# A change to a kernel

A Trainium2 kernel in Tile for eight cores. Each change is traced through the code before it is run; then its result is given, and at the end why.

## The inputs

From the reference program:

~~~python
D_MODEL = 1024
BATCH = 1
SEQ = 1024
DEPTH = 2
HEAD_DIM = 64
N_HEADS = D_MODEL // HEAD_DIM
N_HEADS_A = N_HEADS // 2
N_HEADS_B = N_HEADS - N_HEADS_A
N_HEADS_C = N_HEADS
IDX_HEADS = 16
IDX_DIM = 64
TOPK_MAX = 256
DIL_PATTERNS = ((128, 1), (512, 4), (2048, 16))
Q_BLOCK = 128
D_FF = 2816
CONV_WIDTH = 3
P_DIM = 256
ROPE_THETA = 10000.0
EPS = 1e-6
N_EVEN = (DEPTH + 1) // 2
N_ODD = DEPTH // 2
EVEN_SPLITS = (N_HEADS_A * HEAD_DIM,) * 3 + (N_HEADS_A,) + (N_HEADS_B * HEAD_DIM,) * 3 + (IDX_HEADS * IDX_DIM, IDX_DIM, IDX_HEADS)
WIN_EVEN = int(sum(EVEN_SPLITS))
WIN_ODD = 3 * N_HEADS_C * HEAD_DIM
kernel_name = "fox_dsa_dilated_hybrid_trunk"
_drawn_inputs = setup_float32
def setup_float32(seed: int = 0) -> dict:
    key = jax.random.key(0)
    ks = jax.random.split(key, 24)
    f32 = jnp.float32
    nrm = lambda k, shape, sc: jax.random.normal(k, shape, f32) * sc
    gain = lambda k, shape: 1.0 + 0.05 * jax.random.normal(k, shape, f32)
    return {
        "x": nrm(ks[0], (BATCH, SEQ, D_MODEL), 1.0),
        "p": nrm(ks[1], (DEPTH, BATCH, SEQ, P_DIM), 1.0),
        "norm_mix": gain(ks[2], (DEPTH, D_MODEL)),
        "w_in_even": nrm(ks[3], (N_EVEN, D_MODEL, WIN_EVEN), D_MODEL ** -0.5),
        "b_forget": 3.0 + 0.5 * jax.random.normal(ks[4], (N_EVEN, N_HEADS_A), f32),
        "q_norm_a": gain(ks[5], (N_EVEN, HEAD_DIM)),
        "k_norm_a": gain(ks[6], (N_EVEN, HEAD_DIM)),
        "q_norm_b": gain(ks[7], (N_EVEN, HEAD_DIM)),
        "k_norm_b": gain(ks[8], (N_EVEN, HEAD_DIM)),
        "w_in_odd": nrm(ks[9], (N_ODD, D_MODEL, WIN_ODD), D_MODEL ** -0.5),
        "q_norm_c": gain(ks[10], (N_ODD, HEAD_DIM)),
        "k_norm_c": gain(ks[11], (N_ODD, HEAD_DIM)),
        "w_out": nrm(ks[12], (DEPTH, D_MODEL, D_MODEL), 0.5 * D_MODEL ** -0.5),
        "norm_ffn": gain(ks[13], (DEPTH, D_MODEL)),
        "w_gate": nrm(ks[14], (DEPTH, D_MODEL, D_FF), D_MODEL ** -0.5),
        "w_up": nrm(ks[15], (DEPTH, D_MODEL, D_FF), D_MODEL ** -0.5),
        "conv_w": nrm(ks[16], (DEPTH, CONV_WIDTH, D_FF), CONV_WIDTH ** -0.5),
        "conv_b": nrm(ks[17], (DEPTH, D_FF), 0.02),
        "w_down": nrm(ks[18], (DEPTH, D_FF, D_MODEL), 0.5 * D_FF ** -0.5),
        "norm_ple": gain(ks[19], (DEPTH, D_MODEL)),
        "w_ple_gate": nrm(ks[20], (DEPTH, D_MODEL, D_MODEL), D_MODEL ** -0.5),
        "w_ple_proj": nrm(ks[21], (DEPTH, P_DIM, D_MODEL), 0.5 * P_DIM ** -0.5),
    }
def setup_float32(seed=0):
    import zlib
    import numpy as np
    out = dict(_drawn_inputs(seed))
    spreads = {}
    factors = {'norm_mix': 4.154,
     'q_norm_a': 8.0,
     'k_norm_a': 8.0,
     'q_norm_b': 8.0,
     'k_norm_b': 8.0,
     'q_norm_c': 8.0,
     'k_norm_c': 8.0,
     'conv_b': 6.852,
     'norm_ple': 8.0}
    for name, (base, spread) in spreads.items():
        noise = np.random.default_rng([zlib.crc32(name.encode()), seed]).standard_normal(out[name].shape)
        drawn = base * np.exp(spread * noise) if base else spread * noise
        out[name] = __import__('jax').numpy.asarray(drawn.astype(out[name].dtype))
    for name, factor in factors.items():
        out[name] = (out[name] * factor).astype(out[name].dtype)
    return out
def setup_inputs():
    return {k: jnp.asarray(v).astype(jnp.bfloat16) for k, v in setup_float32(0).items()}
~~~

## The kernel

This version passes the check below. Parts that the changes do not touch are left out, as marked.

~~~python
import numpy as np
import ml_dtypes
import concourse.bass as bass
from concourse import mybir
F32 = mybir.dt.float32
BF = mybir.dt.bfloat16
F16 = mybir.dt.float16
A = mybir.ActivationFunctionType
OP = mybir.AluOpType
AX = mybir.AxisListType
GROUPS = [list(range(8))]
# ... lines 12 to 19 stand in the diff
    p = np.arange(128)
    inv = 10000.0 ** (-np.arange(32, dtype=np.float64) / 32)
    pos = (np.arange(8)[None, :] * 128 + p[:, None]).astype(np.float64)
    ang = pos[:, :, None] * inv[None, None, :]
    cos2 = np.concatenate([np.cos(ang), np.cos(ang)], -1)
    sin2 = np.concatenate([-np.sin(ang), np.sin(ang)], -1)
    cs = np.concatenate([cos2, sin2], -1).astype(np.float32)
    bf = ml_dtypes.bfloat16
    eye = np.eye(128)
    cm = np.where(p[None, :] <= p[:, None], 0.0, NEG)
    j = np.arange(1024)
# ... lines 31 to 33 left out
    mq = np.where(mult(d) > 0, 0.0, NEG)
    mt = mult(j[None, :] - p[:, None])
    cbf = np.concatenate([eye, cm, mq, mt], 1).astype(bf)
    jj = np.arange(1920)
    cw = np.where(jj[None, :] - 896 <= p[:, None], 0.0, NEG).astype(bf)
    tri = (p[:, None] <= p[None, :]) * 1.0
# ... lines 40 to 46 stand in the diff
    nc = tc.nc
    pid = nc.partition_id()
    V, S, G, T = nc.vector, nc.scalar, nc.gpsimd, nc.tensor
    csn, cbfn, cwn, c32n, eye16n = _tables()
    import contextlib
    ctx = contextlib.ExitStack()
    with ctx:
        const = ctx.enter_context(tc.sbuf_pool(name="const", bufs=1))
        ring = ctx.enter_context(tc.sbuf_pool(name="ring", bufs=11))
        act = ctx.enter_context(tc.sbuf_pool(name="act", bufs=1))
        misc = ctx.enter_context(tc.sbuf_pool(name="misc", bufs=1))
        small = ctx.enter_context(tc.sbuf_pool(name="small", bufs=2))
        ps = ctx.enter_context(tc.psum_pool(name="ps", bufs=1))
        def psS(name="S"):
            return ps.tile([128, 1024], F32, name=name, tag="S", bufs=2)
# ... lines 62 to 68 stand in the diff
            chain.append(ins_)
        cbf = const.tile([128, 256], BF, name="cbf")
        tb_bf = nc.inline_tensor(cbfn, name="tb_bf")
        nc.scalar.dma_start(out=cbf[:], in_=tb_bf[:, 0:256])
        identb = cbf[:, 0:128]
        cm = cbf[:, 128:256]
        xown = act.tile([128, 1024], BF, name="xown", offset=104576)
        nc.sync.dma_start(out=xown[:], in_=ins["x"][0, bass.ds(pid * 128, 128), :])
        v1 = misc.tile([92, 128], BF, name="v1")
        nc.scalar.dma_start(out=v1[0:16, :], in_=ins["norm_mix"].rearrange("l (k p) -> (l k) p", p=128))
        w_e = ins["w_in_even"][0].rearrange("(k p) n -> p k n", p=128)
        wqi = act.tile([128, 8, 1104], BF, name="wqi", offset=16384)
        for k in range(0, 8, 2):
            nc.sync.dma_start(out=wqi[:, k:k + 2, :], in_=w_e[:, k:k + 2, 3080:4184])
        cso = const.tile([128, 128], F32, name="cso")
        tb_cs = nc.inline_tensor(csn, name="tb_cs")
        nc.scalar.dma_start(out=cso[:], in_=tb_cs[:, bass.ds(pid * 128, 128)])
        id16 = const.tile([128, 128], F16, name="id16")
        tb_id = nc.inline_tensor(eye16n, name="tb_id")
# ... lines 88 to 104 stand in the diff
        load(wh[:, :, 256:264], w_e[:, :, 1536:1544])
        for i, off in enumerate((1024, 2568)):
            load(wh[:, :, 264 + i * 64:328 + i * 64], w_e[:, :, bass.ds(pid * 64 + off, 64)])
        gains = const.tile([128, 6, 64], BF, name="gains")
        for i, n in enumerate(("q_norm_a", "k_norm_a", "q_norm_b", "k_norm_b", "q_norm_c", "k_norm_c")):
# ... lines 110 to 120 stand in the diff
        v2 = []
        for l in range(2):
            v = misc.tile([66, 128], BF, name=f"v2_{l}")
            load(v[:], ins["conv_w"][l].rearrange("j (c p) -> (j c) p", p=128))
            v2.append(v)
        ptok = misc.tile([128, 2, 256], BF, name="ptok")
        phalo = misc.tile([4, 256], BF, name="phalo")
        for l in range(2):
            load(ptok[:, l, :], ins["p"][l, 0, bass.ds(pid * 128, 128), :])
        load(phalo[:], ins["p"][0, 0].rearrange("(b r) d -> b r d", b=8)[bass.ds((pid + 7) & 7, 1), 124:128, :].rearrange("a r d -> (a r) d"))
        def wtile(src, shape, name, offset=None):
            if offset is None:
                t = ring.tile([128, 8 * 384], BF, name=name, tag="w")
            else:
                t = act.tile([128, 8 * 384], BF, name=name, offset=offset)
            n = 1
# ... lines 137 to 143 stand in the diff
            out = []
            for i, c in enumerate(range(0, total, 384)):
                w = min(384, total - c)
                out.append((lambda c=c, w=w, i=i: wtile(r[:, :, c:c + w], [128, 8, w], f"{name}{i}")))
            return out
        def load_layer(l):
            if l == 0:
                wo = []
                for i, c in enumerate(range(0, 1024, 384)):
                    w = min(384, 1024 - c)
# ... lines 154 to 160 stand in the diff
            wg = cols(ins["w_gate"][l], 2816, f"wg{l}")
            wu = cols(ins["w_up"][l], 2816, f"wu{l}")
            g, u = [], []
            for a, b in zip(wg, wu):
                g.append(a())
                u.append(b())
            rd = ins["w_down"][l].rearrange("(m p) n -> p m n", p=128)
            wd = [wtile(rd[:, m:min(m + 3, 22), :], [128, min(3, 22 - m), 1024], f"wd{l}{m}") for m in range(0, 22, 3)]
            wp = [f() for f in cols(ins["w_ple_gate"][l], 1024, f"wp{l}")]
            wpp = wtile(ins["w_ple_proj"][l].rearrange("(k p) n -> p k n", p=128), [128, 2, 1024], f"wpp{l}")
            return wo, g, u, wd, wp, wpp
        L0w = load_layer(0)
        win1 = [f() for f in cols(ins["w_in_odd"][0], 3072, "wi1")]
# ... lines 174 to 176 left out
        gmix = const.tile([128, 8], F32, name="gmix")
        onesb = const.tile([128, 128], BF, name="onesb")
        V.memset(onesb[:], 1.0)
# ... lines 180 to 187 left out
            return vec[:, o:o + 1]
        def rsqrt_into(out, in_, scale):
            S.activation(out, in_, A.Ln, bias=bias_eps[0:out.shape[0], :], scale=scale)
            S.activation(out, out, A.Exp, scale=-0.5)
        pv = psB((128, 128), BF, name="pvec")
        T.transpose(pv[:, 0:8], v1[0:8, :], identb[0:8, 0:8])
        V.tensor_copy(gmix[:], pv[:, 0:8])
        junk = act.tile([128, 1024], BF, name="junk", offset=77056)
        sso = const.tile([128, 1], F32, name="sso")
        S.activation(junk[:], xown[:], A.Square, accum_out=sso[:])
        rso = const.tile([128, 2], F32, name="rso")
        rsqrt_into(rso[:, 0:1], sso[:], 1.0 / 1024)
        V.tensor_scalar(rso[:, 1:2], rso[:, 0:1], 0.125, None, OP.mult)
        xo = misc.tile([128, 8, 132], F32, name="xo")
        hoh = act.tile([128, 2, 8, 128], F16, name="hoh", offset=62720)
        px = psB((128, 1024), BF, name="pxo")
        for k in range(8):
            T.transpose(px[:, k * 128:k * 128 + 128], xown[:, k * 128:k * 128 + 128], identb)
        pxv = px[:].rearrange("p (k t) -> p k t", k=8)
        ho32 = act.tile([128, 8, 128], F32, name="ho32", offset=34048)
        for c in range(2):
            sl = slice(c * 4, c * 4 + 4)
# ... lines 210 to 222 stand in the diff
            eng.tensor_tensor(out, src, ct, OP.mult)
            eng.tensor_tensor(out, out, tmp, OP.add)
        pk = psB(name="pki")
        pqs = [psB(name="pqi") for _ in range(2)]
        for k in range(8):
            for hl in range(2):
                fl = dict(start=k == 0 and hl == 0, stop=k == 7 and hl == 1)
                T.matmul(pk[:, 0:80], hoh[:, hl, k, :], wqi[:, k, 1024:1104], **fl)
                for c in range(2):
                    T.matmul(pqs[c][:], hoh[:, hl, k, :], wqi[:, k, c * 512:c * 512 + 512], **fl)
# ... lines 233 to 242 left out
        pt = psB((128, 256), F16, name="ptk")
# ... lines 244 to 249 left out
        with tc.collective(replica_groups=GROUPS, shared_outs=[kiall[:], rstd[:]], sems=1) as cc:
            (rs,) = cc.sems
            inc = cc.remote_dma_broadcast_einops(rstd[:], rso[:, 0:1], remote_sem=rs, repeat="R p f -> S p R f")
            inc += cc.remote_dma_broadcast_einops(kiall[:], kst[:], remote_sem=rs, repeat="R p f -> S p R f")
            cc.wait_inc(rs, inc, acquire=[kiall[:], rstd[:]])
        wi = const.tile([128, 16], F32, name="wi")
        V.tensor_scalar(wi[:], pk[:, 64:80], rso[:, 0:1], 0.25, OP.mult, OP.mult)
# ... lines 257 to 259 left out
        qs = act.tile([128, 16, 2, 64], F16, name="qs", offset=58624)
        QT = act.tile([128, 16, 128], F16, name="QT", offset=104576)
        qsf = qs[:].rearrange("p h a d -> p h (a d)")
        ctq = cso[:, 0:64].unsqueeze(1).to_broadcast([128, 4, 64])
        stq = cso[:, 64:128].unsqueeze(1).to_broadcast([128, 4, 64])
# ... lines 265 to 271 stand in the diff
            pt = psB((128, 512), F16, name="ptq")
# ... lines 273 to 279 stand in the diff
                o = lg[:, c * 512:c * 512 + 512]
                T.matmul(o, QT[:, h, :], kiall[:, c * 4:c * 4 + 4, 0:128], start=True, stop=False)
# ... lines 282 to 329 stand in the diff
        pps, hfs = {}, {}
        def prep_a(t):
            pp = pps[t] = psB(name="php")
            for k in range(8):
                lhs = xT[:, k, t * 128:t * 128 + 128]
                T.matmul(pp[:, 0:392], lhs, whi[:, k, :], start=k == 0, stop=False)
                T.matmul(pp[:, 0:264], lhs, wlo[:, k, :], start=False, stop=k == 7)
        def prep_b(t):
# ... lines 338 to 419 stand in the diff
        S.activation(fe[:], fe[:], A.Ln, bias=1.0)
        lf = const.tile([128, 8], F32, name="lf")
        V.scalar_tensor_tensor(lf[:], ff[:], 0.0, fe[:], OP.min, OP.subtract)
        pc = psB(name="pc")
        T.matmul(pc[:, 0:8], tri, lf[:], start=True, stop=True)
        T.matmul(pc[:, 8:16], ones32, lf[:], start=True, stop=True)
# ... lines 426 to 428 left out
        cneg = const.tile([128, 8], F32, name="cneg")
        V.tensor_tensor_scan(inc8[:], ones32[:, 0:8], cc_[:, 8:16], 0.0, OP.mult, OP.add)
        V.tensor_tensor(inc8[:], inc8[:], cc_[:, 8:16], OP.subtract)
        V.tensor_tensor(inc8[:], inc8[:], cc_[:, 0:8], OP.add)
        V.tensor_scalar(cneg[:], inc8[:], -1.0, None, OP.mult)
        V.tensor_scalar(inc8[:], inc8[:], -1.0 / 64, None, OP.mult)
        cpt = const.tile([128, 8, 4], F16, name="cpt")
        for i in range(3):
            V.tensor_copy(cpt[:, :, i], inc8[:])
            if i < 2:
                V.tensor_tensor(inc8[:], inc8[:], cpt[:, :, i], OP.subtract)
        c64 = const.tile([3, 128], F16, name="c64")
        G.memset(c64[:], 64.0)
        cT = misc.tile([3, 1024], F16, name="cT")
        pt = psB((128, 1024), F16, name="ptc")
# ... lines 444 to 456 stand in the diff
                        e = min(W, c + 512)
                        T.matmul(s[:, c:e], Sl(qb * 128, qb * 128 + 128), Sr(c, e), start=True, stop=False)
                        if not fox:
                            T.matmul(s[:, c:e], identb, mask(qb)[:, c:e], start=False, stop=True)
                        else:
                            T.matmul(s[:, c:e], c64[:], cT[:, c:e], start=False, stop=e < W)
                            if e == W:
# ... lines 464 to 501 stand in the diff
            with tc.collective(replica_groups=GROUPS, shared_outs=[dst], sems=1) as cc:
                (rs,) = cc.sems
                inc = cc.remote_dma_broadcast_einops(dst, src, remote_sem=rs, rearrange="R p S f -> S p R f")
                cc.wait_inc(rs, inc, acquire=[dst])
        def sl_(t, lo, hi):
            return lambda a, b: t[lo:hi, a:b]
# ... lines 508 to 516 stand in the diff
        pT = misc.tile([128, 2, 2, 132], BF, name="pT")
        for l in range(2):
            pp = psB((128, 512), BF, name="ppT")
            for k in range(2):
                T.transpose(pp[:, k * 128:k * 128 + 128], ptok[:, l, k * 128:k * 128 + 128], identb)
                if l == 0:
                    T.transpose(pp[:, 256 + k * 4:260 + k * 4], phalo[:, k * 128:k * 128 + 128], identb[0:4, 0:4])
            V.tensor_copy(pT[:, l, :, 4:132], pp[:, 0:256].rearrange("p (k t) -> p k t", k=2))
            if l == 0:
                V.tensor_scalar(pT[:, l, :, 0:4], pp[:, 256:264].rearrange("p (k t) -> p k t", k=2), flg[:], None, OP.mult)
        V.tensor_copy(cso16[:], cso[:])
        for src, n, off in ((v1, 92, 0), (v2[0], 66, 92), (v2[1], 66, 158)):
# ... lines 529 to 597 left out
        def output():
            xb = act.tile([128, 8, 128], BF, name="xb", offset=16384)
            V.tensor_copy(xb[:], xo[:, :, 4:132])
            pt = psB((128, 1024), BF, name="pto")
# ... lines 602 to 606 left out
            with tc.collective(replica_groups=GROUPS, shared_outs=[yall[:]], sems=1) as cc:
                (rs,) = cc.sems
                inc = cc.remote_dma_broadcast_einops(yall[:], yo[:], remote_sem=rs, repeat="R p f -> S p R f")
                cc.wait_inc(rs, inc, acquire=[yall[:]])
# ... lines 611 to 624 left out
        MQ, MT = mqt[:, 0], mqt[:, 1]
# ... lines 626 to 628 left out
        for i in range(8):
            pp = psB(name="pqkv")
# ... lines 631 to 652 left out
        ct = cso16[:, 0:64].unsqueeze(1).to_broadcast([128, 32, 64])
        st = cso16[:, 64:128].unsqueeze(1).to_broadcast([128, 32, 64])
        rope(qkr[:], qk, ct, st, tq)
        for i in range(2):
            pt = psB((128, 1024), F16, name="ptq")
            for j in range(8):
                T.transpose(pt[:, j * 128:j * 128 + 128], qkr[:, i * 16 + 2 * j:i * 16 + 2 * j + 2, :].rearrange("p a b -> p (a b)"), id16[:])
            S.copy(sqk[:, :, i * 128:i * 128 + 128], pt[:].rearrange("p (s t) -> p s t", s=8))
        exchange(rqk[:], sqk[:])
        qT1 = act.tile([128, 1024], F16, name="qT1", offset=81664)
        kT1 = act.tile([128, 1024], F16, name="kT1", offset=83712)
        V.tensor_copy(qT1[:].rearrange("p (r t) -> p r t", r=8), rqk[:, :, 0:128])
# ... lines 665 to 676 stand in the diff
        wo, wg, wu, wd, wp, wpp = L1w
        residual_mm(lambda i, d, k: wo[i][:, k, (d - BL[i][0]) * 128:(d - BL[i][0] + 1) * 128], lambda k: mo1[:, k, :], 8, 0, 130, 2)
        if STOP == "mix1":
            return output()
        ffn(1, wg, wu, wd, 2, 130)
        if STOP == "ffn1":
            return output()
        ple(1, wp, wpp, 4, 128)
        if STOP == "ple1":
            return output()
~~~

## The check

Each version is built for the chip and then run in the instruction-level simulator with its race detector on. The run must end, and the outputs must be finite and agree with the reference within bounds. A version can fail by a data race, a semaphore race, a deadlock, NaN or inf, wrong values, a read of memory that it has not written, or a refusal by the build. The simulator fills memory that was never written with NaN and refuses most reads of bytes that still belong to an earlier tile. Tile gives a tile its slot at its first write; tiles of one tag take their slots in the order in which the code first writes them, while other ready work may be reordered; a deadlock over slots is found when the kernel is built. The race detector takes semaphore waits and drains, with what follows from them, as order. Queue order serves between TensorE's matmuls and transposes, except in the row-tile case below; on another engine it does not order a compute instruction's write after an earlier compute instruction's read, whatever the distance. It also counts as data races, when nothing orders them, two engines on one PSUM bank and 32-partition quadrant, reads included; two matmuls from different row tiles of one tiling mode into one bank and quadrant; and two Pool instructions in which different Q7 cores both read or both write the same 16 partitions, the cores being counted from each operand's start partition. A wait on an engine's compute instruction covers its earlier compute instructions. Most reads of SBUF or PSUM bytes last written under another tensor's name are refused, padding included.

## Change 1, to the kernel above

~~~diff
--- before.py
+++ after.py
@@ -12,8 +12,8 @@
 NEG = -1.0e30
 EPS = 1e-6
 TOPK = 256
-ROUNDS = 11
-STOP = "ple1"
+ROUNDS = 7
+STOP = 'ple1'
 def input_shard_spec():
     return {}
 def _tables():
@@ -40,7 +40,9 @@
     rowb = np.where(np.arange(8)[None, :] * 128 + p[:, None] < TOPK, -1.0e29, 1.0e30)
     flag = np.broadcast_to((np.arange(8) > 0)[None, :] * 1.0, (128, 8))
     io8 = np.broadcast_to(np.arange(8)[None, :], (128, 8))
-    powt = np.broadcast_to(np.array([0.5 ** (r + 2 - j) for r in range(ROUNDS + 1) for j in range(2)])[None, :], (128, 2 * (ROUNDS + 1)))
+    d = [3.0 ** -(r + 1) for r in range(ROUNDS + 1)]
+    powt = [x for r in range(ROUNDS) for x in (d[r + 1] - d[r], -2 * (d[r + 1] - d[r]), d[r])] + [d[0], -2 * d[0], 2 * d[ROUNDS], 0]
+    powt = np.broadcast_to(np.array(powt + [1, -1, TOPK - 0.5, 2 * TOPK - 1025.5])[None, :], (128, 3 * ROUNDS + 8))
     c32 = np.concatenate([tri, np.ones((128, 128)), rowb, flag, io8, powt], 1).astype(np.float32)
     return cs.reshape(128, 1024), cbf, cw, c32, eye.astype(np.float16)
 def kernel(tc, ins, outs):
@@ -62,7 +64,7 @@
         def psB(shape=(128, 512), dt=F32, name="B"):
             return ps.tile(list(shape), dt, name=name, tag="B", bufs=4)
         chain = []
-        def load(out, in_, depth=3):
+        def load(out, in_, depth=7):
             ins_ = nc.sync.dma_start(out=out, in_=in_)
             if len(chain) >= depth:
                 tc.add_manual_dep(ins_.ins, chain[-depth].ins.name, mybir.DependencyInfo(mybir.DependencyClass.Sync, mybir.DependencyReason.DATA), reason="load depth")
@@ -88,17 +90,12 @@
         nc.scalar.dma_start(out=id16[:], in_=tb_id[:, :])
         xhalo = act.tile([4, 1024], BF, name="xhalo", offset=106624)
         load(xhalo[:], ins["x"][0].rearrange("(b r) d -> b r d", b=8)[bass.ds((pid + 7) & 7, 1), 124:128, :].rearrange("a r d -> (a r) d"))
-        c32 = const.tile([128, 280 + 2 * (ROUNDS + 1)], F32, name="c32")
+        c32 = const.tile([128, 280 + 3 * ROUNDS + 8], F32, name="c32")
         tb_32 = nc.inline_tensor(c32n, name="tb_32")
         load(c32[:], tb_32[:, :])
         tri, ones32 = c32[:, 0:128], c32[:, 128:256]
-        rowb, flag, io8, powt = c32[:, 256:264], c32[:, 264:272], c32[:, 272:280], c32[:, 280:]
-        xsrc = ins["x"][0].rearrange("(t p) d -> p t d", p=128)
-        xts = []
-        for t in range(8):
-            xt_ = act.tile([128, 1024], BF, name="xtok", tag="xtok", bufs=4, offset=96384)
-            load(xt_[:], xsrc[:, t, :])
-            xts.append(xt_)
+        rowb, flag, io8, powt = c32[:, 256:264], c32[:, 264:272], c32[:, 272:280], c32[:, 280:280 + 3 * ROUNDS + 4]
+        pm1, need = c32[:, 284 + 3 * ROUNDS:286 + 3 * ROUNDS], c32[:, 286 + 3 * ROUNDS:288 + 3 * ROUNDS]
         wh = act.tile([128, 8, 392], BF, name="wh", offset=79616)
         for i, off in enumerate((0, 512, 1544, 2056)):
             load(wh[:, :, i * 64:i * 64 + 64], w_e[:, :, bass.ds(pid * 64 + off, 64)])
@@ -110,11 +107,17 @@
             load(gains[:, i, :], ins[n][0:1, :].to_broadcast([128, 64]))
         bfg = const.tile([128, 8], BF, name="bfg")
         load(bfg[:], ins["b_forget"][0:1, :].to_broadcast([128, 8]))
+        xsrc = ins["x"][0].rearrange("(t p) d -> p t d", p=128)
+        xts = []
+        for t in range(8):
+            xt_ = act.tile([128, 1024], BF, name=f"xtok{t}", offset=96384 + t * 2048 if t < 4 else 38144 + (t - 4) * 2048)
+            load(xt_[:], xsrc[:, t, :])
+            xts.append(xt_)
+        cs = const.tile([128, 8, 128], F32, name="cs")
+        load(cs[:].rearrange("p a b -> p (a b)"), tb_cs[:, :])
         cwo = act.tile([128, 1024], BF, name="cwo", offset=75008)
         tb_cw = nc.inline_tensor(cwn, name="tb_cw")
         load(cwo[:], tb_cw[:, bass.ds(896 - pid * 128, 1024)])
-        cs = const.tile([128, 8, 128], F32, name="cs")
-        load(cs[:].rearrange("p a b -> p (a b)"), tb_cs[:, :])
         for i, n in enumerate(("norm_ffn", "norm_ple")):
             load(v1[16 + i * 16:32 + i * 16, :], ins[n].rearrange("l (k p) -> (l k) p", p=128))
         load(v1[48:92, :], ins["conv_b"].rearrange("l (k p) -> (l k) p", p=128))
@@ -137,7 +140,7 @@
             for s in shape[1:]:
                 n *= s
             v = t[:, 0:n].rearrange("p (a b) -> p a b", a=shape[1])
-            load(v, src)
+            load(v, src, 3)
             return v
         def cols(src, total, name):
             r = src.rearrange("(k p) n -> p k n", p=128)
@@ -154,7 +157,7 @@
                     t = ring.tile([128, 8 * 384], BF, name=f"wo0{i}", tag="w")
                     v = t[:, 0:8 * w].rearrange("p (a b) -> p a b", a=8)
                     for hf in range(2):
-                        load(v[hf * 64:hf * 64 + 64], ins["w_out"][0, hf * 512:hf * 512 + 512, c:c + w].rearrange("(r p) n -> p r n", p=64))
+                        load(v[hf * 64:hf * 64 + 64], ins["w_out"][0, hf * 512:hf * 512 + 512, c:c + w].rearrange("(r p) n -> p r n", p=64), 3)
                     wo.append(v)
             else:
                 wo = [f() for f in cols(ins["w_out"][1], 1024, "wo1")]
@@ -210,13 +213,6 @@
             V.tensor_tensor(ho32[:, sl], pxv[:, sl], gmix[:, sl].unsqueeze(2).to_broadcast([128, 4, 128]), OP.mult)
             V.tensor_copy(hoh[:, 0, sl], ho32[:, sl])
             V.tensor_tensor(hoh[:, 1, sl], ho32[:, sl], hoh[:, 0, sl], OP.subtract)
-        flg = const.tile([128, 1], F32, name="flg")
-        V.tensor_copy(flg[:], flag[:, bass.ds(pid, 1)])
-        S.copy(xo[:, :, 4:132], pxv)
-        ph = psB((128, 512), BF, name="pxh")
-        for k in range(8):
-            T.transpose(ph[:, k * 4:k * 4 + 4], xhalo[:, k * 128:k * 128 + 128], identb[0:4, 0:4])
-        V.tensor_scalar(xo[:, :, 0:4], ph[:, 0:32].rearrange("p (k t) -> p k t", k=8), flg[:], None, OP.mult)
         def rope(out, src, ct, st, tmp, eng=V):
             eng.tensor_tensor(tmp[..., 0:32], src[..., 32:64], st[..., 0:32], OP.mult)
             eng.tensor_tensor(tmp[..., 32:64], src[..., 0:32], st[..., 32:64], OP.mult)
@@ -265,7 +261,7 @@
         for c in range(4):
             sl = slice(c * 4, c * 4 + 4)
             S.activation(qi32[:, sl, :], pqs[c // 2][:, (c % 2) * 256:(c % 2) * 256 + 256].rearrange("p (h d) -> p h d", h=4), A.Copy, scale=rso[:, 1:2])
-            eng = G if c in (1, 3) else V
+            eng = G if c >= 2 else V
             rope(qr32[:, sl, :], qi32[:, sl, :], ctq, stq, tqi[:, sl, :], eng=eng)
             eng.tensor_copy(qs[:, sl, 0, :], qr32[:, sl, :])
             eng.tensor_tensor(qs[:, sl, 1, :], qr32[:, sl, :], qs[:, sl, 0, :], OP.subtract)
@@ -273,7 +269,28 @@
             for h in range(4):
                 T.transpose(pt[:, h * 128:h * 128 + 128], qsf[:, c * 4 + h, :], id16[:])
             S.copy(QT[:, sl, :].rearrange("p h q -> p (h q)"), pt[:])
+        flg = const.tile([128, 1], F32, name="flg")
+        V.tensor_copy(flg[:], flag[:, bass.ds(pid, 1)])
+        S.copy(xo[:, :, 4:132], pxv)
+        ph = psB((128, 512), BF, name="pxh")
+        for k in range(8):
+            T.transpose(ph[:, k * 4:k * 4 + 4], xhalo[:, k * 128:k * 128 + 128], identb[0:4, 0:4])
+        V.tensor_scalar(xo[:, :, 0:4], ph[:, 0:32].rearrange("p (k t) -> p k t", k=8), flg[:], None, OP.mult)
+        g64 = const.tile([128, 8], F32, name="g64")
+        V.tensor_scalar(g64[:], gmix[:], 64.0, None, OP.mult)
+        whi = act.tile([128, 8, 392], F16, name="whi", offset=85888)
+        wlo = act.tile([128, 8, 264], F16, name="wlo", offset=92160)
+        for k in range(8):
+            S.activation(whi[:, k, :], wh[:, k, :], A.Copy, scale=g64[:, k:k + 1])
+            V.scalar_tensor_tensor(wlo[:, k, :], wh[:, k, 0:264], g64[:, k:k + 1], whi[:, k, 0:264], OP.mult, OP.subtract)
+        xT = act.tile([128, 8, 1024], BF, name="xT", offset=0)
+        for t in range(8):
+            px = psB((128, 1024), BF, name="px")
+            for k in range(8):
+                T.transpose(px[:, k * 128:k * 128 + 128], xts[t][:, k * 128:k * 128 + 128], identb)
+            (V.tensor_copy if t % 2 else S.copy)(xT[:, :, t * 128:t * 128 + 128], px[:].rearrange("p (k t) -> p k t", k=8))
         acc = act.tile([128, 1024], F32, name="acc", offset=70912)
+        acc1 = act.tile([128, 1024], F32, name="acc1", offset=50432)
         for h in range(16):
             lg = psS("lg")
             for c in range(2):
@@ -282,48 +299,38 @@
                 T.matmul(o, QT[:, h, :], kiall[:, c * 4:c * 4 + 4, 128:256], start=False, stop=True)
             R = act.tile([128, 1024], F32, name="R", tag="R", bufs=3, offset=34048)
             S.activation(R[:], lg[:], A.Relu)
-            if h == 0:
-                V.tensor_scalar(acc[:], R[:], wi[:, 0:1], None, OP.mult)
+            ac = (acc, acc1)[h % 2]
+            if h < 2:
+                V.tensor_scalar(ac[:], R[:], wi[:, h:h + 1], None, OP.mult)
             else:
-                V.scalar_tensor_tensor(acc[:], R[:], wi[:, h:h + 1], acc[:], OP.mult, OP.add)
-        g64 = const.tile([128, 8], F32, name="g64")
-        V.tensor_scalar(g64[:], gmix[:], 64.0, None, OP.mult)
-        whi = act.tile([128, 8, 392], F16, name="whi", offset=85888)
-        wlo = act.tile([128, 8, 264], F16, name="wlo", offset=92160)
-        w32 = act.tile([128, 8, 264], F32, name="w32", offset=16384)
-        for k in range(0, 8, 2):
-            sl = slice(k, k + 2)
-            gb = g64[:, sl].unsqueeze(2)
-            G.tensor_tensor(w32[:, sl, :], wh[:, sl, 0:264], gb.to_broadcast([128, 2, 264]), OP.mult)
-            G.tensor_copy(whi[:, sl, 0:264], w32[:, sl, :])
-            G.tensor_tensor(wlo[:, sl, :], w32[:, sl, :], whi[:, sl, 0:264], OP.subtract)
-            G.tensor_tensor(whi[:, sl, 264:392], wh[:, sl, 264:392], gb.to_broadcast([128, 2, 128]), OP.mult)
-        xT = act.tile([128, 8, 1024], BF, name="xT", offset=0)
-        for t in range(8):
-            px = psB((128, 1024), BF, name="px")
-            for k in range(8):
-                T.transpose(px[:, k * 128:k * 128 + 128], xts[t][:, k * 128:k * 128 + 128], identb)
-            (V.tensor_copy if t % 2 else S.copy)(xT[:, :, t * 128:t * 128 + 128], px[:].rearrange("p (k t) -> p k t", k=8))
+                V.scalar_tensor_tensor(ac[:], R[:], wi[:, h:h + 1], ac[:], OP.mult, OP.add)
         lnr = const.tile([128, 8], F32, name="lnr")
         rs64 = const.tile([128, 8], F32, name="rs64")
         r2 = const.tile([128, 8], F32, name="r2")
         V.tensor_scalar(rs64[:], rstd[:].rearrange("p t a -> p (t a)"), 1.0 / 64, None, OP.mult)
         V.scalar_tensor_tensor(r2[:], rs64[:], 64.0, rs64[:], OP.mult, OP.mult)
         S.activation(lnr[:], rs64[:], A.Ln)
-        g32 = const.tile([128, 4, 64], F32, name="g32")
         g16 = const.tile([128, 2, 64], F16, name="g16")
-        G.tensor_copy(g32[:], gains[:, 0:4, :])
+        gqk = const.tile([128, 64], F32, name="gqk")
+        gb = const.tile([128, 2, 64], F32, name="gb")
+        G.tensor_copy(gb[:], gains[:, 2:4, :])
+        G.tensor_scalar(gb[:, 0, :], gb[:, 0, :], 0.125, None, OP.mult)
+        G.tensor_tensor(gqk[:], gains[:, 0, :], gains[:, 1, :], OP.mult)
+        G.tensor_scalar(gqk[:], gqk[:], 0.125, None, OP.mult)
+        ctb = act.tile([128, 8, 2, 64], F32, name="ctb", offset=16384)
+        stb = act.tile([128, 8, 2, 64], F32, name="stb", offset=20480)
+        for i in range(2):
+            G.tensor_tensor(ctb[:, :, i, :], cs[:, :, 0:64], gb[:, i, :].unsqueeze(1).to_broadcast([128, 8, 64]), OP.mult)
+            for j in range(2):
+                G.tensor_tensor(stb[:, :, i, j * 32:j * 32 + 32], cs[:, :, 64 + j * 32:96 + j * 32], gb[:, i, 32 - j * 32:64 - j * 32].unsqueeze(1).to_broadcast([128, 8, 32]), OP.mult)
         G.tensor_copy(g16[:], gains[:, 4:6, :])
-        G.tensor_tensor(g32[:, 1, :], gains[:, 0, :], gains[:, 1, :], OP.mult)
-        G.tensor_scalar(g32[:, 1, :], g32[:, 1, :], 0.125, None, OP.mult)
-        G.tensor_scalar(g32[:, 2, :], gains[:, 2, :], 0.125, None, OP.mult)
         G.tensor_scalar(g16[:, 0, :], gains[:, 4, :], 0.125, None, OP.mult)
         fb = const.tile([128, 1], F32, name="fb")
         V.tensor_copy(fb[:], bfg[:, bass.ds(pid, 1)])
         VAB = act.tile([128, 8, 192], F16, name="VAB", offset=58624)
         VA, VB = VAB[:, :, 0:128], VAB[:, :, 64:192]
         G.memset(VAB[:, :, 64:128], 1.0)
-        nhl = act.tile([128, 8, 2, 5, 64], F16, name="nhl", offset=34048)
+        nhl = act.tile([128, 8, 2, 4, 64], F16, name="nhl", offset=34048)
         nhf = nhl[:].rearrange("p t h a d -> p t h (a d)")
         QK = act.tile([128, 6, 8, 128], F16, name="QK", offset=46336)
         ff = const.tile([128, 8], F32, name="ff")
@@ -338,82 +345,43 @@
             pp = pps[t]
             ssp = small.tile([128, 4], F32, name="ssp")
             jk = small.tile([128, 64], BF, name="jk")
+            S.activation(ff[:, t:t + 1], pp[:, 256:264][:, bass.ds(pid, 1)], A.Identity, scale=rs64[:, t:t + 1], bias=fb[:])
             for j in range(4):
                 S.activation(jk[:], pp[:, j * 64:j * 64 + 64], A.Square, scale=1.0 / 64, accum_out=ssp[:, j:j + 1])
             S.activation(ssp[:], ssp[:], A.Ln, bias=bias_eps[:], scale=r2[:, t:t + 1])
             S.activation(ssp[:], ssp[:], A.Exp, bias=lnr[:, t:t + 1], scale=-0.5)
-            hf_ = hfs[t] = small.tile([128, 4, 64], F32, name="hf")
-            hr = small.tile([128, 2, 64], F32, name="hr")
-            S.activation(hf_[:, 0, :], pp[:, 0:64], A.Copy, scale=ssp[:, 0:1])
+            hn = hfs[t] = small.tile([128, 4, 64], F32, name="hn")
+            hf_ = small.tile([128, 4, 64], F32, name="hf")
+            ht = small.tile([128, 2, 64], F32, name="ht")
+            V.tensor_tensor(hn[:], pp[:, 0:256].rearrange("p (a b) -> p a b", a=4), ssp[:].unsqueeze(2).to_broadcast([128, 4, 64]), OP.mult)
             S.activation(VAB[:, t, :].rearrange("p (a b) -> p a b", a=3)[:, 0::2, :], pp[:, 264:392].rearrange("p (a b) -> p a b", a=2), A.Copy, scale=rs64[:, t:t + 1])
-            V.scalar_tensor_tensor(hf_[:, 1, :], pp[:, 64:128], ssp[:, 1:2], g32[:, 1, :], OP.mult, OP.mult)
-            for i in range(2):
-                V.scalar_tensor_tensor(hr[:, i, :], pp[:, 128 + i * 64:192 + i * 64], ssp[:, 2 + i:3 + i], g32[:, 2 + i, :], OP.mult, OP.mult)
-            V.tensor_scalar(ff[:, t:t + 1], pp[:, 256:264][:, bass.ds(pid, 1)], rs64[:, t:t + 1], fb[:], OP.mult, OP.add)
-            ht = small.tile([128, 2, 64], F32, name="ht")
-            rope(hf_[:, 2:4, :], hr[:], cs[:, t, 0:64].unsqueeze(1).to_broadcast([128, 2, 64]), cs[:, t, 64:128].unsqueeze(1).to_broadcast([128, 2, 64]), ht[:], eng=G)
+            rope(hf_[:, 2:4, :], hn[:, 2:4, :], ctb[:, t], stb[:, t], ht[:], eng=G)
+            G.tensor_copy(hf_[:, 0, :], hn[:, 0, :])
+            G.tensor_tensor(hf_[:, 1, :], hn[:, 1, :], gqk[:], OP.mult)
             hv = hf_[:].rearrange("p (h i) d -> p h i d", h=2)
             G.tensor_copy(nhl[:, t, :, 0:4:2, :], hv)
             G.tensor_tensor(nhl[:, t, :, 1:4:2, :], hv, nhl[:, t, :, 0:4:2, :], OP.subtract)
-            G.tensor_copy(nhl[:, t, :, 4, :], nhl[:, t, :, 2, :])
         def prep_d(t):
             pt = psB((128, 1024), F16, name="pt")
             for hd in range(2):
-                for n, c in enumerate((0, 128, 192)):
-                    T.transpose(pt[:, (hd * 3 + n) * 128:(hd * 3 + n) * 128 + 128], nhf[:, t, hd, c:c + 128], id16[:])
+                o = pt[:, hd * 384:hd * 384 + 384]
+                T.transpose(o[:, 0:128], nhf[:, t, hd, 0:128], id16[:])
+                T.transpose(o[:, 128:256], nhf[:, t, hd, 128:256], id16[:])
+                T.transpose(o[0:64, 256:384], nhf[:, t, hd, 192:256], id16[:])
+                T.transpose(o[64:128, 256:384], nhf[:, t, hd, 128:192], id16[:])
             S.copy(QK[:, :, t, :], pt[:, 0:768].rearrange("p (a b) -> p a b", a=6))
-        for i in range(11):
+        for i in range(13):
             if i < 8:
                 prep_a(i)
             if 0 <= i - 1 < 8:
                 prep_b(i - 1)
-            if 0 <= i - 3:
-                prep_d(i - 3)
+            if 0 <= i - 5:
+                prep_d(i - 5)
         qkT = {}
         for hd in range(2):
             for n, nm in enumerate(("QHL", "KHL", "KLH")):
                 qkT[nm, hd] = QK[:, hd * 3 + n, :, :].rearrange("p t q -> p (t q)")
         cso16 = const.tile([128, 128], F16, name="cso16")
-        tk = const.tile([128, 8], F32, name="tk")
-        steps = const.tile([128, 2 * (ROUNDS + 1)], F32, name="steps")
-        mn, mx, thr, cnt, u = (tk[:, i:i + 1] for i in range(5))
-        hp_ctx = tc.high_priority(offset=600)
-        hp_ctx.__enter__()
-        V.tensor_reduce(mn, acc[:], axis=AX.X, op=OP.min)
-        V.tensor_reduce(mx, acc[:], axis=AX.X, op=OP.max)
-        V.tensor_tensor(acc[:], acc[:], cwo[:], OP.add)
-        sm = acc
-        wid = tk[:, 5:6]
-        V.tensor_tensor(wid, mx, mn, OP.subtract)
-        V.tensor_scalar(wid, wid, 1.0001, 1e-30, OP.mult, OP.add)
-        V.tensor_scalar(thr, wid, 0.5, mn, OP.mult, OP.add)
-        V.tensor_scalar(steps[:], powt, wid, None, OP.mult)
-        junk2 = act.tile([128, 1024], BF, name="junk2", offset=66784)
-        for r in range(ROUNDS):
-            V.tensor_scalar(junk2[:], sm[:], thr, None, OP.is_ge, OP.add, accum_out=cnt)
-            V.tensor_scalar(u, cnt, TOPK - 0.5, steps[:, 2 * r + 1:2 * r + 2], OP.is_ge, OP.mult)
-            V.scalar_tensor_tensor(thr, u, steps[:, 2 * r:2 * r + 1], thr, OP.subtract, OP.add)
-        hi = tk[:, 6:7]
-        V.tensor_scalar(hi, thr, steps[:, 2 * ROUNDS - 2:2 * ROUNDS - 1], None, OP.add)
-        V.tensor_scalar(junk2[:], sm[:], hi, None, OP.is_ge, OP.add, accum_out=cnt)
-        big = act.tile([128, 1024], F32, name="big", offset=62720)
-        V.tensor_scalar(big[:], sm[:], hi, -2.0e30, OP.is_ge, OP.mult)
-        V.tensor_tensor(big[:], big[:], sm[:], OP.add)
-        v8 = const.tile([128, 8], F32, name="v8")
-        j8 = const.tile([128, 8], F32, name="j8")
-        V.max(v8[:], big[:])
-        V.tensor_scalar(u, cnt, -1.0, TOPK - 1.0, OP.mult, OP.add)
-        V.tensor_scalar(u, u, 7.0, None, OP.min)
-        V.scalar_tensor_tensor(j8[:], io8, u, v8[:], OP.is_equal, OP.mult, accum_out=thr)
-        V.tensor_scalar(thr, thr, rowb[:, bass.ds(pid, 1)], -1.0e29, OP.min, OP.max)
-        mko = act.tile([128, 1024], BF, name="mko", offset=77056)
-        V.tensor_scalar(mko[:], sm[:], thr, NEG, OP.is_lt, OP.mult)
-        mall = act.tile([128, 8, 1024], BF, name="mall", offset=16384)
-        with tc.collective(replica_groups=GROUPS, shared_outs=[mall[:]], sems=1) as cc:
-            (rs,) = cc.sems
-            inc = cc.remote_dma_broadcast_einops(mall[:], mko[:], remote_sem=rs, repeat="R p f -> S p R f")
-            cc.wait_inc(rs, inc, acquire=[mall[:]])
-        hp_ctx.__exit__(None, None, None)
         fe = const.tile([128, 8], F32, name="fe")
         V.scalar_tensor_tensor(fe[:], ff[:], -1.0, ff[:], OP.mult, OP.min)
         S.activation(fe[:], fe[:], A.Exp)
@@ -444,13 +412,18 @@
         for t in range(8):
             T.transpose(pt[0:3, t * 128:t * 128 + 128], cpt[:, t, 0:3], id16[:])
         S.copy(cT[:], pt[0:3, :])
-        def attention(Sl, Sr, passes, mask, Vaug, vrow, dst, dcol, mulT=None, fox=False):
+        def attention(Sl, Sr, passes, mask, Vaug, vrow, dst, dcol, mulT=None, fox=False, par=0):
             srow = 64 - vrow
             negm = small.tile([128, 8], F32, name="negm")
-            mm = act.tile([128, 8, 1024], BF, name="mm", tag="mm", offset=0) if not fox else act.tile([128, 8, 128], BF, name="dg", offset=85888)
+            halves = []
             for hf in range(2):
-                qe = hf * 4 + 4
-                for qb in range(hf * 4, qe):
+                qs_, qe = hf * 4, hf * 4 + 4
+                Wm = qe * 128
+                if fox:
+                    mm = act.tile([128, 4, 128], BF, name="dg", tag="dg", bufs=2, offset=85888)
+                else:
+                    mm = act.tile([128, 4, Wm], BF, name="mm", tag=f"mm{hf}{par if not hf else 0}", offset=4096 if hf else par * 12288)
+                def first(qb, mm=mm, qs_=qs_):
                     W = (qb + 1) * 128
                     s = psS("S")
                     for c in range(0, W, 512):
@@ -464,38 +437,58 @@
                                 T.matmul(s[:, W - 128:W], identb, cm, start=False, stop=True)
                     V.tensor_reduce(negm[:, qb:qb + 1], s[:, 0:W], axis=AX.X, op=OP.max, negate=True)
                     if not fox:
-                        V.tensor_scalar(mm[:, qb, 0:W], mask(qb), negm[:, qb:qb + 1], None, OP.add)
+                        V.tensor_scalar(mm[:, qb - qs_, 0:W], mask(qb), negm[:, qb:qb + 1], None, OP.add)
                     else:
-                        V.tensor_scalar(mm[:, qb, :], identb, negm[:, qb:qb + 1], None, OP.mult)
-                o = psB(name="o")
-                for kb in range(qe):
-                    q0 = max(kb, hf * 4)
+                        V.tensor_scalar(mm[:, qb - qs_, :], identb, negm[:, qb:qb + 1], None, OP.mult)
+                live = {}
+                def second(kb, mm=mm, qs_=qs_, qe=qe, live=live):
+                    q0 = max(kb, qs_)
                     n = (qe - q0) * 128
-                    st = psB(name="st")
-                    for i, (kf, qf_) in enumerate(passes):
-                        T.matmul(st[:, 0:n], kf(kb * 128, kb * 128 + 128), qf_(q0 * 128, q0 * 128 + n), start=i == 0, stop=False)
-                    if not fox:
-                        for qb in range(q0, qe):
-                            T.matmul(st[:, (qb - q0) * 128:(qb - q0) * 128 + 128], mm[:, qb, kb * 128:kb * 128 + 128], identb, start=False, stop=qb == qe - 1)
-                    else:
-                        T.matmul(st[:, 0:n], onesb[:], mm[:, q0:qe, :], start=False, stop=kb != q0)
-                        if kb == q0:
-                            T.matmul(st[:, 0:128], cm, identb, start=False, stop=True)
-                    P = act.tile([128, 512], BF, name="P", tag="P", bufs=3, offset=96384)
-                    if fox:
-                        S.activation(P[:, 0:n], st[:, 0:n], A.Exp, bias=cneg[:, kb:kb + 1])
-                    else:
-                        S.activation(P[:, 0:n], st[:, 0:n], A.Exp)
-                    if mulT is not None:
-                        off = (q0 - kb) * 128
-                        V.tensor_tensor(P[:, 0:n], P[:, 0:n], mulT[:, off:off + n], OP.mult)
-                    T.matmul(o[:, 512 - n:512], Vaug[:, kb, :], P[:, 0:n], start=kb == 0, stop=kb == qe - 1)
-                rec = act.tile([128, 512], F32, name="rec", tag="rec", bufs=2, offset=99456)
-                S.activation(rec[vrow:vrow + 64, :], o[srow:srow + 64, :], A.Ln)
-                S.activation(rec[vrow:vrow + 64, :], rec[vrow:vrow + 64, :], A.Exp, scale=-1.0)
-                V.tensor_tensor(dst[vrow:vrow + 64, hf * 4:qe, dcol:dcol + 128],
-                                o[vrow:vrow + 64, :].rearrange("p (a b) -> p a b", a=4),
-                                rec[vrow:vrow + 64, :].rearrange("p (a b) -> p a b", a=4), OP.mult)
+                    if kb < qe:
+                        st = psB(name="st")
+                        for i, (kf, qf_) in enumerate(passes):
+                            T.matmul(st[:, 0:n], kf(kb * 128, kb * 128 + 128), qf_(q0 * 128, q0 * 128 + n), start=i == 0, stop=False)
+                        if not fox:
+                            for qb in range(q0, qe):
+                                T.matmul(st[:, (qb - q0) * 128:(qb - q0) * 128 + 128], mm[:, qb - qs_, kb * 128:kb * 128 + 128], identb, start=False, stop=qb == qe - 1)
+                        else:
+                            T.matmul(st[:, 0:n], onesb[:], mm[:, q0 - qs_:4, :], start=False, stop=kb != q0)
+                            if kb == q0:
+                                T.matmul(st[:, 0:128], cm, identb, start=False, stop=True)
+                        P = act.tile([128, 512], BF, name="P", tag="P", bufs=3, offset=96384)
+                        if fox:
+                            S.activation(P[:, 0:n], st[:, 0:n], A.Exp, bias=cneg[:, kb:kb + 1])
+                        else:
+                            S.activation(P[:, 0:n], st[:, 0:n], A.Exp)
+                        if mulT is not None:
+                            off = (q0 - kb) * 128
+                            V.tensor_tensor(P[:, 0:n], P[:, 0:n], mulT[:, off:off + n], OP.mult)
+                        live[kb] = (P, n)
+                    if kb > 0:
+                        P, n = live.pop(kb - 1)
+                        if kb == 1:
+                            live["o"] = psB(name="o")
+                        o = live["o"]
+                        T.matmul(o[:, 512 - n:512], Vaug[:, kb - 1, :], P[:, 0:n], start=kb == 1, stop=kb == qe)
+                    if kb == qe:
+                        rec = act.tile([128, 512], F32, name="rec", tag="rec", bufs=2, offset=99456)
+                        S.activation(rec[vrow:vrow + 64, :], o[srow:srow + 64, :], A.Ln)
+                        S.activation(rec[vrow:vrow + 64, :], rec[vrow:vrow + 64, :], A.Exp, scale=-1.0)
+                        V.tensor_tensor(dst[vrow:vrow + 64, qs_:qe, dcol:dcol + 128],
+                                        o[vrow:vrow + 64, :].rearrange("p (a b) -> p a b", a=4),
+                                        rec[vrow:vrow + 64, :].rearrange("p (a b) -> p a b", a=4), OP.mult)
+                halves.append(([lambda qb=qb, f=first: f(qb) for qb in range(qs_, qe)], [lambda kb=kb, f=second: f(kb) for kb in range(qe + 1)]))
+            return halves
+        def run_attention(halves):
+            prev = []
+            for p1, p2 in list(halves) + [([], [])]:
+                n1 = max(len(p1), 1)
+                for i in range(n1):
+                    if i < len(p1):
+                        p1[i]()
+                    for j in range(len(prev) * i // n1, len(prev) * (i + 1) // n1):
+                        prev[j]()
+                prev = p2
         so = misc.tile([128, 8, 132], F16, name="so", tag="so")
         mo = misc.tile([128, 8, 132], F16, name="mo", tag="mo")
         def exchange(dst, src):
@@ -508,9 +501,56 @@
         def precise(hd):
             q, k, k2 = qkT["QHL", hd], qkT["KHL", hd], qkT["KLH", hd]
             return (sl_(q, 0, 64), sl_(k, 0, 64), ((sl_(k, 0, 128), sl_(q, 0, 128)), (sl_(k2, 0, 128), sl_(q, 0, 128))))
-        attention(*precise(0), None, VA, 0, so, 4, fox=True)
         V.memset(so[:, 0, 0:4], 0.0)
-        attention(*precise(1), lambda qb: mall[:, qb, 0:(qb + 1) * 128], VB, 64, so, 4)
+        run_attention(attention(*precise(0), None, VA, 0, so, 4, fox=True))
+        with tc.high_priority():
+            tk = const.tile([128, 8], F32, name="tk")
+            steps = const.tile([128, 3 * ROUNDS + 4], F32, name="steps")
+            mn, mx, thr, u, wid, hi, usum, sgn = (tk[:, i:i + 1] for i in range(8))
+            Tt = const.tile([128, 2], F32, name="Tt")
+            cnt2 = const.tile([128, 2], F32, name="cnt2")
+            bb = const.tile([128, 2], F32, name="bb")
+            bd = const.tile([128, 2], F32, name="bd")
+            V.tensor_tensor(acc[:], acc[:], acc1[:], OP.add)
+            sm = act.tile([128, 1024], F32, name="sm", offset=104576)
+            G.tensor_tensor(sm[:], acc[:], cwo[:], OP.add)
+            V.tensor_reduce(mn, acc[:], axis=AX.X, op=OP.min)
+            V.tensor_reduce(mx, acc[:], axis=AX.X, op=OP.max)
+            V.tensor_tensor(wid, mx, mn, OP.subtract)
+            V.tensor_scalar(wid, wid, 1.0001, 1e-30, OP.mult, OP.add)
+            V.tensor_scalar(steps[:], powt, wid, None, OP.mult)
+            V.scalar_tensor_tensor(Tt[:], pm1, mn, steps[:, 3 * ROUNDS:3 * ROUNDS + 2], OP.mult, OP.add)
+            junk2 = act.tile([128, 1024], BF, name="junk2", offset=66784)
+            junk3 = act.tile([128, 1024], BF, name="junk3", offset=68832)
+            for r in range(ROUNDS):
+                S.activation(junk3[:], sm[:], A.Sign, bias=Tt[:, 1:2], accum_out=cnt2[:, 1:2])
+                V.tensor_scalar(junk2[:], sm[:], Tt[:, 0:1], None, OP.is_ge, OP.add, accum_out=cnt2[:, 0:1])
+                V.tensor_tensor(Tt[:], Tt[:], steps[:, 3 * r:3 * r + 2], OP.add)
+                V.tensor_tensor(bb[:], cnt2[:], need, OP.is_ge)
+                V.tensor_scalar(bd[:], bb[:], steps[:, 3 * r + 2:3 * r + 3], None, OP.mult, OP.add, accum_out=usum)
+                V.scalar_tensor_tensor(Tt[:], pm1, usum, Tt[:], OP.mult, OP.add)
+            V.tensor_scalar(hi, Tt[:, 0:1], steps[:, 3 * ROUNDS + 2:3 * ROUNDS + 3], None, OP.add)
+            nhi = const.tile([128, 1], F32, name="nhi")
+            V.tensor_scalar(nhi[:], hi, -1.0, None, OP.mult)
+            S.activation(junk3[:], sm[:], A.Sign, bias=nhi[:], accum_out=sgn)
+            big = act.tile([128, 1024], F32, name="big", offset=62720)
+            V.tensor_scalar(big[:], sm[:], hi, -2.0e30, OP.is_ge, OP.mult)
+            V.tensor_tensor(big[:], big[:], sm[:], OP.add)
+            v8 = const.tile([128, 8], F32, name="v8")
+            j8 = const.tile([128, 8], F32, name="j8")
+            V.max(v8[:], big[:])
+            V.tensor_scalar(u, sgn, -0.5, TOPK - 1.0 - 512.0, OP.mult, OP.add)
+            V.tensor_scalar(u, u, 7.0, 0.0, OP.min, OP.max)
+            V.scalar_tensor_tensor(j8[:], io8, u, v8[:], OP.is_equal, OP.mult, accum_out=thr)
+            V.tensor_scalar(thr, thr, rowb[:, bass.ds(pid, 1)], -1.0e29, OP.min, OP.max)
+            mko = act.tile([128, 1024], BF, name="mko", offset=77056)
+            V.tensor_scalar(mko[:], sm[:], thr, NEG, OP.is_lt, OP.mult)
+            mall = act.tile([128, 8, 1024], BF, name="mall", offset=16384)
+            with tc.collective(replica_groups=GROUPS, shared_outs=[mall[:]], sems=1) as cc:
+                (rs,) = cc.sems
+                inc = cc.remote_dma_broadcast_einops(mall[:], mko[:], remote_sem=rs, repeat="R p f -> S p R f")
+                cc.wait_inc(rs, inc, acquire=[mall[:]])
+        run_attention(attention(*precise(1), lambda qb: mall[:, qb, 0:(qb + 1) * 128], VB, 64, so, 4))
         V.tensor_copy(so[:, 1:8, 0:4], so[:, 0:7, 128:132])
         exchange(mo[:], so[:])
         wo, wg, wu, wd, wp, wpp = L0w
@@ -665,12 +705,14 @@
         V.tensor_copy(kT1[:].rearrange("p (r t) -> p r t", r=8), rqk[:, :, 128:256])
         so1 = misc.tile([128, 8, 130], F16, name="so1", tag="so")
         mo1 = misc.tile([128, 8, 130], F16, name="mo1", tag="mo")
+        halves = []
         for e in range(2):
             Vg = act.tile([128, 8, 128], F16, name=f"Vg{e}", offset=85760 + e * 2048)
             G.memset(Vg[:], 1.0)
             V.tensor_copy(Vg[:, :, e * 64:e * 64 + 64], rv[:, :, e * 64:e * 64 + 64])
             q1, k1 = sl_(qT1, e * 64, e * 64 + 64), sl_(kT1, e * 64, e * 64 + 64)
-            attention(q1, k1, ((k1, q1),), lambda qb: MQ[:, 896 - qb * 128:1024], Vg, e * 64, so1, 2, mulT=MT)
+            halves += attention(q1, k1, ((k1, q1),), lambda qb: MQ[:, 896 - qb * 128:1024], Vg, e * 64, so1, 2, mulT=MT, par=e)
+        run_attention(halves)
         V.memset(so1[:, 0, 0:2], 0.0)
         V.tensor_copy(so1[:, 1:8, 0:2], so1[:, 0:7, 128:130])
         exchange(mo1[:], so1[:])
~~~

### Trace

1. Hunks in order.
- ROUNDS goes from 11 to 7; STOP only changes its quotes.
- `powt` becomes a ternary table of 3·ROUNDS+8 columns.
- `load` default depth goes from 3 to 7; the `wtile` loads and the layer-0 `w_out` loads pass 3.
- `c32` is widened; `powt`, `pm1`, `need` are sliced from it.
- `xtok` becomes eight tiles at 96384.. and 38144..; `cs` loads before `cwo`.
- The `flg`/`xo`/`ph` block moves from before `rope` to after the `QT` loop.
- Pool takes c = 2, 3 of the index rope.
- `whi`, `wlo`, `xT` move before the head loop; `w32` goes; `acc1` is added at 50432.
- `ctb`, `stb`, `gb`, `gqk` replace `g32`; `nhl` shrinks to 4 columns of 64.
- `prep_b`, `prep_d` and the pipeline depth change.
- Top-k moves after fox attention and becomes a two-threshold search with `sm`, `junk3`.
- `attention` returns closures; `mm`, `dg` split in halves; layer 1 interleaves two heads.

2. Table widths. With ROUNDS = 7: 7 × 3 = 21, plus 4, plus 4 gives 29 = 3·7+8. `c32` has 280+29 columns. `powt` is 280:305, `pm1` is 305:307 (284+21 = 305), `need` is 307:309. `steps` has 25 columns, and the last read is column 23. The widths agree.

3. Search arithmetic. At r = 0, `Tt` starts at mn + wid/3 and -(mn + 2wid/3). The Sign sum at the upper threshold compares with 2·256-1025.5 = -513.5, which is count ≥ 255.25 ignoring ties, so 256. `bb` sums to 0, 1 or 2, times d[r]. The step moves the lower threshold by d[r+1]-d[r], so from mn + d0 to mn + d1 + usum. The negative side moves by -2(d[r+1]-d[r]) and minus usum, giving -(mn + 2d1 + usum). After round 6 the lower threshold is base + d[7], and `hi` adds 2·d[7], the upper edge of the bracket. The values are consistent.

4. Rope tables. `stb` half j=0 uses `gb[:, i, 32:64]` with sine 64:96, and the rope multiplies src 32:64 by st 0:32, so the gain matches its source. `gb[:, 0]` carries 0.125. `gqk` carries the product times 0.125, as before.

5. `nhl` with 4 blocks. Slots 0, 2 hold high parts and 1, 3 hold residuals. The old third transpose took columns 192:320, namely slot 3 and a copy of slot 2. The new one puts 192:256 on partitions 0:64 and 128:192 on 64:128. Input partitions are all 128, so both use the same row tile and only the column tile differs. All 128 rows of the S.copy source are written.

6. `prep_d` lag. At most one `pp` and one `pt` are added per trip in tag B, and `prep_b` drains `pp` one trip later. `hn`, `hf`, `ht` have bufs 2 and Tile inserts the waits. Pool never touches PSUM: `hn` is copied by Vector first.

7. `xtok` and `acc1` addresses. `xtok4` to `xtok7` cover 38144 to 46336, above `ho32` (34048 + 4096 = 38144). `R` spans 34048 to 46336, and its slots wait for the `xT` transposes, which precede it. `acc1` is 50432 to 54528 and lies inside `QK` (46336 + 12288 = 58624). `QK` is first written in `prep_d`, while the last read of `acc1` is written after fox attention. Can the read run first? `V.tensor_tensor(acc[:], acc[:], acc1[:], OP.add)` needs only the head loop and needs no new slot, so the scheduler may place it ahead of `QK`. Not a cycle in itself.

8. Moved `xo` copy. `pxo` (tag B) now has its last reader `S.copy(xo[:, :, 4:132], pxv)` after the `QT` loop. `pxo`, `pki` and two `pqi` fill four slots, and `ptk` is fifth. That S.copy needs only `pxo` and `xo`, so it can be pulled forward and free a slot. No cycle.

9. Moved halo read. Does something between the old and new place take the bytes of `xhalo`? `xhalo = act.tile([4, 1024], BF, ..., offset=106624)` occupies 106624 to 108672. `QT = act.tile([128, 16, 128], F16, ..., offset=104576)` takes 16·128·2 = 4096 bytes, 104576 to 108672. They overlap by 2048 bytes. Formerly the `xhalo` transposes were written before the first `QT` write; now they follow all four `QT` copies.

10. Can those transposes be pulled forward as in steps 7 and 8? They write `ph = psB((128, 512), BF, name="pxh")`, tag B, bufs 4. Tiles of one tag are first written in code order, so `ph` follows the four `ptq` tiles of the c loop. Trips:
- c=0: `ptq0` is transposed; it is freed only after `S.copy(QT[:, 0:4, :]...)`. That is the first write of `QT`, which must get its range, held by `xhalo`.
- c=1 and 2: `ptq1` and `ptq2` are filled, and their copies write the same `QT`.
- c=3: `ptq3` takes the fourth slot once `pxo`, `pki`, `pqi` and `ptk` are gone.
- `ph` is fifth: it needs the slot of `ptq0`.

`ptq0` waits for `QT`, `QT` for the release of `xhalo`, that release for the `ph` transposes, `ph` for `ptq0`. The circle is closed and no spare slot of B breaks it. The tag order rules out placing `ph` ahead.

11. Could the range be granted by bytes? Heads 0 to 7 use 104576 to 106624, outside `xhalo`; then c=0 and 1 would drain and `ph` would get a slot. But a tile takes its slot whole at its first write, so the first copy already needs 108672 as its end. The allocator itself is unseen.

12. Remaining places. `sm` at 104576 follows the last `QT` read. `mm` tags: par 0 at 0 and par 1 at 12288, each 4·512·2 = 4096 bytes; half 1 sits at 4096 with 8192 bytes, ending at 12288; the areas are disjoint. `dg` needs two slots of 1024 at 85888, over `whi` after its use. In `second`, `o` is first written at kb = 1 after the `st` of kb 1, then closes at kb = qe; at most `o` plus `st` tiles hold B, and those drain through `P`. The `P` of kb-1 is consumed one trip later, within 3 slots.

13. The arithmetic, operands and attention rewrite show nothing wrong. The halo read moved past the first write of the tile laid over it, with four PSUM slots all pinned behind that write, is a cycle on every schedule that keeps the tag order, and it would be found at build, before any race or value. Forecast: a deadlock over slots between `QT`, `xhalo`, the `ptq` tiles and `pxh`.

Verdict before the run: it deadlocks (chance of passing: 15 in 100).

### Result

The version deadlocked.

~~~text
concourse.bass_interp.DeadlockException: Deadlock detected!
Tile so1_2672 (needed by I-3018, InstMemset from kernel.py::716) is waiting for a slot of tag 'so' of pool 'misc' (bufs=1); all of that tag's slots are held by so_1204.
Tile QT_447 (needed by I-460, InstTensorCopy from kernel.py::271) is waiting for a slot of tag 'offset=104576 bytes=4096 bufs=1 align_bytes=32' of pool 'act' (bufs=1); live tiles on the bytes of that tag's free slots: xhalo_134.
Tile pxh_503 (needed by I-504, InstMatmult from kernel.py::277) is waiting for a slot of tag 'B' of pool 'ps' (bufs=4); all of that tag's slots are held by ptq_455, ptq_468, ptq_481, ptq_494.
Tile mall_1443 (needed by I-1444, InstRemoteDMABroadcastHostgenTriggerAnt from kernel.py::549) is waiting for a slot of tag 'offset=16384 bytes=16384 bufs=1 align_bytes=32' of pool 'act' (bufs=1); live tiles on the bytes of that tag's free slots: ctb_757, stb_758.
Tile wg04_212 (needed by I-213, InstDMACopy from kernel.py::68) is waiting for a slot of tag 'w' of pool 'ring' (bufs=11); all of that tag's slots are held by wg00_196, wg01_200, wg02_204, wg03_208, wo00_187, wo01_190, wo02_193, wu00_198, wu01_202, wu02_206, wu03_210.
If the tiles on a line above must be live at the same time, raise bufs= for their tag or give some of them another tag.
If tiles on the same bytes must be live at the same time, give one of them other bytes, for example with offset= or a larger ring window.
Core 0, ins I-215, InstDMACopy from kernel.py::68 deadlocked waiting for instruction I-213, InstDMACopy from kernel.py::68 to start in instruction I-215
Core 0, ins I-217, InstDMACopy from kernel.py::68 deadlocked waiting for instruction I-215, InstDMACopy from kernel.py::68 to start in instruction I-217
Core 0, ins I-225, InstDMACopy from kernel.py::68 deadlocked waiting for instruction I-223, InstDMACopy from kernels/tile_own_0e255ecf
~~~

## Trying a fix

Steps 9 and 10 found it. `QT_447` waits at I-460 for bytes held by `xhalo_134`; `pxh_503` waits at I-504 for a tag B slot, and `ptq_455`, `ptq_468`, `ptq_481` and `ptq_494` hold all four. The halo transposes must precede the `QT` loop. Step 7's `acc1` read, likewise past `QK`, moves too.

~~~diff
--- before.py
+++ after.py
@@ -259,4 +259,11 @@
         ctq = cso[:, 0:64].unsqueeze(1).to_broadcast([128, 4, 64])
         stq = cso[:, 64:128].unsqueeze(1).to_broadcast([128, 4, 64])
+        flg = const.tile([128, 1], F32, name="flg")
+        V.tensor_copy(flg[:], flag[:, bass.ds(pid, 1)])
+        S.copy(xo[:, :, 4:132], pxv)
+        ph = psB((128, 512), BF, name="pxh")
+        for k in range(8):
+            T.transpose(ph[:, k * 4:k * 4 + 4], xhalo[:, k * 128:k * 128 + 128], identb[0:4, 0:4])
+        V.tensor_scalar(xo[:, :, 0:4], ph[:, 0:32].rearrange("p (k t) -> p k t", k=8), flg[:], None, OP.mult)
         for c in range(4):
             sl = slice(c * 4, c * 4 + 4)
@@ -270,11 +277,4 @@
                 T.transpose(pt[:, h * 128:h * 128 + 128], qsf[:, c * 4 + h, :], id16[:])
             S.copy(QT[:, sl, :].rearrange("p h q -> p (h q)"), pt[:])
-        flg = const.tile([128, 1], F32, name="flg")
-        V.tensor_copy(flg[:], flag[:, bass.ds(pid, 1)])
-        S.copy(xo[:, :, 4:132], pxv)
-        ph = psB((128, 512), BF, name="pxh")
-        for k in range(8):
-            T.transpose(ph[:, k * 4:k * 4 + 4], xhalo[:, k * 128:k * 128 + 128], identb[0:4, 0:4])
-        V.tensor_scalar(xo[:, :, 0:4], ph[:, 0:32].rearrange("p (k t) -> p k t", k=8), flg[:], None, OP.mult)
         g64 = const.tile([128, 8], F32, name="g64")
         V.tensor_scalar(g64[:], gmix[:], 64.0, None, OP.mult)
@@ -305,4 +305,5 @@
             else:
                 V.scalar_tensor_tensor(ac[:], R[:], wi[:, h:h + 1], ac[:], OP.mult, OP.add)
+        V.tensor_tensor(acc[:], acc[:], acc1[:], OP.add)
         lnr = const.tile([128, 8], F32, name="lnr")
         rs64 = const.tile([128, 8], F32, name="rs64")
@@ -512,5 +513,4 @@
             bb = const.tile([128, 2], F32, name="bb")
             bd = const.tile([128, 2], F32, name="bd")
-            V.tensor_tensor(acc[:], acc[:], acc1[:], OP.add)
             sm = act.tile([128, 1024], F32, name="sm", offset=104576)
             G.tensor_tensor(sm[:], acc[:], cwo[:], OP.add)
~~~

With `pxh` ahead of the four `ptq` tiles, the slots of `pxo`, `pki` and `ptk` can serve it without any `QT` write, so `xhalo` is released first. The later `acc1` sum is the same arithmetic, placed before `QK`. The other waiting tiles in the message look downstream. What remains is risk hidden behind the early stop: another slot cycle, a race or a value in the rewritten search or attention, none of which has yet run. Chance of passing: 68 in 100.

The patched version passed the check.

The run confirms that the patch cures the fault: the build orders the kernel, and the simulator ends with outputs within bounds, though the patched version was not run on a chip. "must precede the `QT` loop" is too strong, since other bytes for `xhalo` could also break the circle. The patch gives up the later place of the `xo` block. No run tested the `acc1` hunk alone, so its need is not proven. That `pki` and `ptk` drain without a `QT` write rests in part on left-out lines between 233 and 249; the pass agrees with it.

## Why change 1 failed

The rule behind the circle stands under the check: a tile gets its slot at its first write, and tiles of one tag are first written in code order. Before the change the halo transposes stood above the first `QT` write, so `pxh` came ahead of the `ptq` tiles and the shared bytes were free in time. The waits of `so1`, `mall` and `wg04` were likely consequences of the stall; the patch changes none of those tiles, and the patched version passes.

On a chip. The build stops while the instructions are being ordered, so no program exists and nothing reaches a chip.

The trace in hindsight. The forecast was right. Steps 9 and 10 decided it, and both hold. The doubt of step 11, that the range might be granted by bytes, is settled: the message has `QT` waiting for its whole range of 4096 bytes. The sizes of step 12 hold on a recount: the half-1 `mm` takes 4 × 1024 × 2 = 8192 bytes and ends at 12288, and each `dg` slot takes 4 × 128 × 2 = 1024 bytes. Step 7 is loose in one place: of the three `R` slots only the two from 38144 to 46336 lie on `xtok4` to `xtok7`, while the first, 34048 to 38144, lies on `ho32`; nothing in the forecast rests on it. The pass of the patched version also bears out step 13 where it found nothing wrong in the arithmetic and the attention rewrite, as far as the check reaches.

To carry over. When a block holding a tile's last read moves below the first write of a tile laid over its bytes, check whether that read also needs a slot of a tag whose slots are all held by earlier tiles that cannot be released before the overlaying tile is written.
